# A change to a kernel

A Trainium2 kernel in Tile for eight cores. Each change is traced through the code before it is run; then its result is given, and at the end why.

## The inputs

From the reference program:

~~~python
D_MODEL = 1024
BATCH = 1
SEQ = 256
DEPTH = 2
GRID_W = 64
CTX_LEN = 256
EPS = 1e-6
CONV_CH = 512
CONV_WIDTH = 31
N_HEADS = 8
HEAD_DIM = 64
V_DIM = 2 * HEAD_DIM
QK_W = N_HEADS * 2 * HEAD_DIM
ATTN_W = N_HEADS * V_DIM
Q_BLOCK = 128
ROPE_BASE = 10000.0
POOL_CH = 512
POOL_WINDOWS = (2, 4, 8, 16)
POOL_GROUP = POOL_CH // len(POOL_WINDOWS)
N_BRANCH = 3
D_FF = -(-(8 * D_MODEL) // (3 * 256)) * 256
N_MOD = 6
COL_A = 0
COL_Q = COL_A + 2 * CONV_CH
COL_K = COL_Q + QK_W
COL_V = COL_K + QK_W
COL_P = COL_V + ATTN_W
COL_G = COL_P + POOL_CH
IN_W = COL_G + N_BRANCH * D_MODEL
kernel_name = "hybrid_conv_diffattn_pool_dit_block"
~~~

## The kernel

This version passes the check below. Parts that the changes do not touch are left out, as marked.

~~~python
import math
import numpy as np
import concourse.bass as bass
import concourse.tile as tile
from concourse import mybir
from concourse.masks import make_identity
BF = mybir.dt.bfloat16
F16 = mybir.dt.float16
F32 = mybir.dt.float32
ACT = mybir.ActivationFunctionType
ALU = mybir.AluOpType
AX = mybir.AxisListType
GROUPS = [list(range(8))]
EPS = 1e-6
def input_shard_spec():
    ax = ("core_a", "core_b", "hbm")
    return {"w_out": (None, ax, None), "w_ffn_out": (None, ax, None)}
def _rope_tables():
    pos = np.arange(256)
    row, col = pos // 64, pos % 64
    inv = 10000.0 ** (-np.arange(0, 32, 2, dtype=np.float64) / 32)
    cos = np.zeros((128, 512), np.float32)
# ... lines 23 to 27 left out
        sg = -1.0 if j < 16 else 1.0
# ... lines 29 to 46 left out
def kernel(tc, ins, outs):
# ... lines 48 to 55 left out
    with es:
# ... lines 57 to 60 left out
        sm = es.enter_context(tc.sbuf_pool(name="sm", bufs=3))
        psp = es.enter_context(tc.psum_pool(name="psp", bufs=8))
        def ps(name, shape=(128, 512), dt=F32):
            return psp.tile(list(shape), dt, name=name, tag="ps")
        def exch(dst, src, pattern, kind, stream, sizes=None):
            with tc.collective(replica_groups=GROUPS, shared_outs=[dst], sems=1, stream=stream) as cc:
                (r,) = cc.sems
                inc = cc.remote_dma_broadcast_einops(dst, src, remote_sem=r, sizes=sizes, **{kind: pattern})
                cc.wait_inc(r, inc, acquire=[dst])
        fly = []
        def sl(o, i):
            nc.sync.dma_start(out=o, in_=i)
        def ld(o, i, depth=3):
            d = nc.sync.dma_start(out=o, in_=i)
            if len(fly) >= depth:
                tc.add_manual_dep(d.ins, fly[-depth].ins.name,
                                  mybir.DependencyInfo(mybir.DependencyClass.Sync, mybir.DependencyReason.DATA))
            fly.append(d)
        t1 = cst.tile([16, 128], BF, name="t1")
        nc.sync.dma_start(out=t1[0:8, :], in_=ins["c"][0].rearrange("(k p) -> k p", p=128))
        nc.scalar.dma_start(out=t1[8:16, :], in_=ins["c_ctx"].rearrange("(k p) -> k p", p=128))
        W = [dict(), dict()]
        def win(l, key, cols):
            n = sum(c[1] for c in cols)
            t = wp.tile([128, 8, n], BF, name=f"w_{key}{l}")
            o = 0
            src = ins["w_in"][l].rearrange("(k p) c -> p k c", p=128)
            for base, n_ in cols:
                ld(t[:, :, o:o + n_], src[:, :, bass.ds(pid * n_ + base, n_)])
                o += n_
            W[l][key] = t
        def wmod_a(l):
            t = wp.tile([128, 8, 256], BF, name=f"wma{l}", tag="wma", bufs=1)
            ld(t[:], ins["w_mod"][l].rearrange("(k p) c -> p k c", p=128)[:, :, bass.ds(pid * 256, 256)])
            W[l]["ma"] = t
        def wmod_b(l):
            t = act.tile([128, 8, 512], BF, name=f"wmb{l}", tag="wmb", bufs=1)
            src = ins["w_mod"][l].rearrange("(k p) c -> p k c", p=128)
            for h in range(2):
                ld(t[:, 4 * h:4 * h + 4], src[:, 4 * h:4 * h + 4, bass.ds(pid * 512 + 2048, 512)])
            W[l]["mb"] = t
        def wrest1(l):
            t = wp.tile([128, 4, 128], BF, name=f"w_yc{l}")
            ld(t[:], ins["w_pool_out"][l].rearrange("(g p) c -> p g c", p=128)[:, :, bass.ds(pid * 128, 128)])
            W[l]["yc"] = t
            t = wp.tile([128, 4, 128], BF, name=f"w_pg{l}")
            ld(t[:], ins["w_pool_group"][l].rearrange("g c d -> c g d"))
            W[l]["pg"] = t
            t = wp.tile([128, 4, 128], BF, name=f"w_ya{l}")
            ld(t[:], ins["w_conv_out"][l].rearrange("(q j) c -> q j c", j=4)[:, :, bass.ds(pid * 128, 128)])
            W[l]["ya"] = t
            t = wp.tile([128, 8, 128], BF, name=f"w_yb{l}")
            ld(t[:], ins["w_attn_out"][l].rearrange("(k p) c -> p k c", p=128)[:, :, bass.ds(pid * 128, 128)])
            W[l]["yb"] = t
            t = wp.tile([128, 1024], BF, name=f"w_o{l}")
            ld(t[:], ins["w_out"][l])
            W[l]["o"] = t
        def wffn(l):
            t = wp.tile([128, 2, 8, 352], BF, name=f"w_fi{l}")
            src = ins["w_ffn_in"][l].rearrange("(k p) c -> p k c", p=128)
            for kh in range(2):
                for h in range(2):
                    ld(t[:, h, 4 * kh:4 * kh + 4], src[:, 4 * kh:4 * kh + 4, bass.ds(pid * 352 + 2816 * h, 352)])
            W[l]["fi"] = t
            t = wp.tile([128, 3, 1024], BF, name=f"w_fo{l}")
            ld(t[:, 0:2], ins["w_ffn_out"][l][0:256, :].rearrange("(a p) c -> p a c", p=128))
            ld(t[0:96, 2], ins["w_ffn_out"][l][256:352, :])
            W[l]["fo"] = t
        def wgate(l):
            t = wp.tile([128, 3, 8, 128], BF, name=f"w_g{l}")
            src = ins["w_in"][l].rearrange("(k p) c -> p k c", p=128)
            for i in range(3):
                ld(t[:, i], src[:, :, bass.ds(pid * 128 + 4608 + 1024 * i, 128)])
            W[l]["g"] = t
        xin = {}
        def load_x(s, nm):
            xin[s] = act.tile([128, 2, 1024], BF, name=f"xin_{s}", tag=f"rss{s}", bufs=1)
            nc.scalar.dma_start(out=xin[s][:], in_=ins[nm][0].rearrange("(t p) d -> p t d", p=128))
# ... lines 139 to 142 left out
        t2 = cst.tile([96, 128], BF, name="t2")
        sl(t2[:], ins["b_mod"].rearrange("l (g p) -> (l g) p", p=128))
        t5 = cst.tile([16, 128], BF, name="t5")
        sl(t5[:], ins["g_pre_mix"].rearrange("l (k p) -> (l k) p", p=128))
        win(0, "q", [(1024, 128)])
        t4 = cst.tile([34, 128], BF, name="t4")
# ... lines 149 to 155 left out
        rope = cst.tile([128, 2, 512], F16, name="rope")
# ... lines 157 to 159 left out
        band = cst.tile([128, 2, 256], F16, name="band")
        sl(band[:], band_d[bass.ds(pid, 1), :, :, :].rearrange("o p a t -> p (o a) t"))
        lamr = cst.tile([128, 4, 2, 64], BF, name="lamr")
        for i, nm in enumerate(("lam_q1", "lam_k1", "lam_q2", "lam_k2")):
            sl(lamr[:, i], ins[nm][:, :].unsqueeze(0).to_broadcast([128, 2, 64]))
        t3 = cst.tile([64, 128], BF, name="t3")
        for i, nm in enumerate(("g_post_mix", "g_pre_ffn", "g_post_ffn")):
# ... lines 167 to 171 left out
        for s, nm in (("x", "x"), ("c", "ctx")):
            xown_in[s] = act.tile([32, 1024], BF, name=f"xown_in_{s}", tag=f"ya{s}", bufs=1)
            sl(xown_in[s][:], ins[nm][0][bass.ds(pid * 32, 32), :])
        lnp = cst.tile([128, 2, 2, 4], BF, name="lnp")
        for i, nm in enumerate(("conv_ln_g", "conv_ln_b")):
# ... lines 177 to 190 left out
        id16 = cst.tile([128, 128], F16, name="id16")
        make_identity(nc, id16[:])
        idb = cst.tile([128, 128], BF, name="idb")
        nc.vector.tensor_copy(idb[:], id16[:])
        id32 = cst.tile([128, 128], F32, name="id32")
        m2 = cst.tile([128, 64], F16, name="m2")
        perm = cst.tile([128, 128], F16, name="perm")
        def more_consts():
            nc.vector.tensor_copy(id32[:], id16[:])
            nc.vector.tensor_add(m2[:], id16[:, 0:64], id16[:, 64:128])
            pv, iv = (t[:].rearrange("p (a b c) -> p a b c", b=2, c=16) for t in (perm, id16))
            for b in range(2):
                nc.vector.tensor_copy(pv[:, :, b], iv[:, :, 1 - b])
        ones = cst.tile([128, 1], BF, name="ones")
        nc.gpsimd.memset(ones[:], 1.0)
        ones16 = cst.tile([128, 1], F16, name="ones16")
        nc.gpsimd.memset(ones16[:], 1.0)
        mhalf = cst.tile([128, 2], F32, name="mhalf")
        nc.gpsimd.memset(mhalf[:], -0.5)
        upad = {}
        for s in "xc":
            upad[s] = cst.tile([128, 288], F16, name=f"upad_{s}")
            nc.gpsimd.memset(upad[s][:], 0.0)
        def rsqrt_cols(name, ss, n, scale, parts=128):
            v = sm.tile([128, 2], F32, name=f"v_{name}", tag="rs_v")
            nc.vector.tensor_scalar(out=v[:parts, :n], in0=ss, scalar1=scale, scalar2=EPS, op0=ALU.mult, op1=ALU.add)
            r = sm.tile([128, 2], F32, name=f"r_{name}", tag="rs_r")
            nc.gpsimd.tensor_tensor(r[:parts, :n], v[:parts, :n], mhalf[:parts, :n], op=ALU.pow)
            return r
        cT = ps("cT", (128, 16), BF)
        nc.tensor.transpose(cT[:], t1[:], idb[0:16, 0:16])
        cth = cst.tile([128, 16], F32, name="cth")
        nc.scalar.activation(cth[:], cT[:], ACT.Tanh, scale=0.5)
        chalf = cst.tile([128, 16], F32, name="chalf")
        nc.vector.tensor_scalar(out=chalf[:], in0=cT[:], scalar1=0.5, scalar2=None, op0=ALU.mult)
        sc = cst.tile([128, 2, 8], F16, name="sc")
        nc.vector.scalar_tensor_tensor(out=sc[:].rearrange("p s k -> p (s k)"), in0=cth[:], scalar=1.0, in1=chalf[:], op0=ALU.add, op1=ALU.mult)
        modr = {}
        def mod_part(l, keys, stream):
            n = sum(W[l][key].shape[2] // 128 for key in keys)
            pt = ps(f"mod{keys[0]}{l}", (128, n, 2))
            o = 0
            offs = []
            for key in keys:
                nk_ = W[l][key].shape[2] // 128
                for j in range(nk_):
                    for k in range(8):
                        nc.tensor.matmul(pt[:, o + j], W[l][key][:, k, j * 128:(j + 1) * 128], sc[:, :, k], start=k == 0, stop=k == 7)
                offs.append((key, o, nk_))
                o += nk_
            snd = cst.tile([128, n, 2], F32, name=f"ms{keys[0]}{l}")
            nc.vector.tensor_copy(snd[:], pt[:])
            rcv = cst.tile([128, 8, n, 2], F32, name=f"mr{keys[0]}{l}")
            exch(rcv[:], snd[:], "R p j s -> S p R j s", "repeat", stream)
            for key, o_, nk_ in offs:
                modr[key, l] = rcv[:, :, o_:o_ + nk_]
        bmT = cst.tile([128, 2, 48], F32, name="bmT")
        vT = cst.tile([128, 80], F32, name="vT")
        gain = {nm: vT[:, 16 * i:16 * i + 16].rearrange("p (l k) -> p l k", l=2) for i, nm in enumerate(("pm", "om", "pf", "of"))}
        pscale = vT[:, 64:72].rearrange("p (l g) -> p l g", l=2)
        subg = cst.tile([128, 2], F32, name="subg")
        bgh = cst.tile([128, 6], F32, name="bgh")
        cwT = cst.tile([128, 34], F32, name="cwT")
        lnh = cst.tile([128, 2, 2, 4], F32, name="lnh")
        lam_init = [0.8 - 0.6 * math.exp(-0.3 * l) for l in range(2)]
        nlam = cst.tile([128, 2], F32, name="nlam")
        def vec_first():
            pt = ps("bmTp", (128, 96), BF)
            nc.tensor.transpose(pt[:], t2[:], idb[0:96, 0:96])
            nc.vector.tensor_copy(bmT[:].rearrange("p l g -> p (l g)"), pt[:])
            pt = ps("vTp0", (128, 16), BF)
            nc.tensor.transpose(pt[:], t5[:], idb[0:16, 0:16])
            nc.vector.tensor_copy(vT[:, 0:16], pt[:])
        def vec_conv():
            pt = ps("cwTp", (128, 34), BF)
            nc.tensor.transpose(pt[:], t4[:], idb[0:34, 0:34])
            nc.vector.tensor_copy(cwT[:], pt[:])
        def vec_lam():
            lpr = act.tile([128, 2, 2, 64], F32, name="lpr", tag="fg", bufs=2)
            for i in range(2):
                nc.vector.tensor_tensor(lpr[:, i], lamr[:, 2 * i], lamr[:, 2 * i + 1], op=ALU.mult)
            lsum = cst.tile([128, 2, 2], F32, name="lsum")
            nc.vector.tensor_reduce(out=lsum[:], in_=lpr[:], op=ALU.add, axis=AX.X)
            lexp = cst.tile([128, 2, 2], F32, name="lexp")
            nc.scalar.activation(lexp[:], lsum[:], ACT.Exp)
            nc.vector.tensor_sub(nlam[:], lexp[:, 1], lexp[:, 0])
            for l in range(2):
                nc.vector.tensor_scalar(out=nlam[:, l:l + 1], in0=nlam[:, l:l + 1], scalar1=-lam_init[l], scalar2=None, op0=ALU.add)
        def vec_rest():
            pt = ps("vTp", (128, 64), BF)
            nc.tensor.transpose(pt[:], t3[:], idb[0:64, 0:64])
            nc.vector.tensor_copy(vT[:, 16:80], pt[:])
            nc.vector.tensor_scalar(out=bgh[:], in0=vT[:, 74:80], scalar1=0.5, scalar2=None, op0=ALU.mult)
            for l in range(2):
                nc.vector.tensor_scalar(out=subg[:, l:l + 1], in0=vT[:, 72 + l:73 + l], scalar1=1.0 - lam_init[l], scalar2=None, op0=ALU.mult)
        xT = {}
        sx = {}
        def own(s):
            pt = ps(f"xown_{s}", (128, 8, 32), BF)
            for k in range(8):
                nc.tensor.transpose(pt[:, k], xown_in[s][:, k * 128:(k + 1) * 128], idb[0:32, 0:32])
            xT[s] = cst.tile([128, 8, 32], F32, name=f"xT_{s}")
            nc.scalar.copy(xT[s][:], pt[:])
        D = {}
        PW = {}
        def prep_d(l):
            D[l] = wp.tile([128, 16, 64], F16, name=f"D{l}")
            nc.vector.tensor_tensor(D[l][:], m2[:].unsqueeze(1).to_broadcast([128, 16, 64]),
                                    cwT[:, 16 * l:16 * l + 16].unsqueeze(2).to_broadcast([128, 16, 64]), op=ALU.mult)
        def prep(l):
            pgT = wp.tile([128, 4, 128], BF, name=f"pgT{l}", tag="pgT", bufs=1)
            pt = ps(f"pgTp{l}", (128, 4, 128), BF)
            for g in range(4):
                nc.tensor.transpose(pt[:, g], W[l]["pg"][:, g], idb[:])
            nc.vector.tensor_copy(pgT[:], pt[:])
            ws = wp.tile([128, 4, 128], F16, name=f"wps{l}", tag="wps", bufs=1)
            nc.vector.tensor_tensor(ws[:], W[l]["yc"][:], pscale[:, l].unsqueeze(2).to_broadcast([128, 4, 128]), op=ALU.mult)
            pw = ps(f"pw{l}", (128, 4, 128))
            for g in range(4):
                gt = pgT[:, g].rearrange("p (q j) -> p j q", j=4)
                for j in range(4):
                    nc.tensor.matmul(pw[32 * g:32 * g + 32, j], gt[:, j], ws[:, g], start=True, stop=True,
                                     tile_position=(0, 32 * g))
            PW[l] = wp.tile([128, 4, 128], F16, name=f"PW{l}")
            nc.vector.tensor_copy(PW[l][:], pw[:])
        xhat = {}
        xss = {}
        def norm_a(s):
            ss = sm.tile([128, 2], F32, name=f"ss0{s}", tag="ss0")
            xss[s] = ss
            junk = act.tile([128, 1024], BF, name=f"junk{s}", tag="zn", bufs=1)
            nc.scalar.activation(junk[:], xin[s][:, 0], ACT.Square, accum_out=ss[:, 0:1])
            junk2 = act.tile([128, 1024], BF, name=f"junk2{s}", tag="zt", bufs=1)
            nc.vector.scalar_tensor_tensor(out=junk2[:], in0=xin[s][:, 1], scalar=1.0, in1=xin[s][:, 1], op0=ALU.mult, op1=ALU.mult, accum_out=ss[:, 1:2])
        def norm_b(s):
            r = rsqrt_cols(f"x0{s}", xss[s][:], 2, 1.0 / 1024)
            xhat[s] = act.tile([128, 2, 1024], F16, name=f"xhat{s}", tag=f"rs{s}", bufs=1)
            for t in range(2):
                nc.vector.tensor_scalar(out=xhat[s][:, t], in0=xin[s][:, t], scalar1=r[:, t:t + 1], scalar2=None, op0=ALU.mult)
# ... lines 330 to 337 left out
        def mod_fin_a(l):
            m = cst.tile([128, 16, 2], F32, name=f"mA{l}")
            nc.vector.tensor_tensor(m[:].rearrange("p (r j) s -> p r j s", j=2), modr["ma", l],
                                    bmT[:, l, 0:16].rearrange("p (r j) -> p r j", j=2).unsqueeze(3).to_broadcast([128, 8, 2, 2]), op=ALU.add)
            A = cst.tile([128, 2, 8], F32, name=f"A1_{l}")
            for i in range(2):
                nc.vector.scalar_tensor_tensor(out=A[:, i], in0=m[:, 8:16, i], scalar=1.0, in1=gain["pm"][:, l], op0=ALU.add, op1=ALU.mult)
            for i, s in enumerate("xc"):
                mod[l, s, "A1"] = A[:, i]
                mod[l, s, "B1"] = m[:, 0:8, i]
        def mod_fin_b(l):
            m = cst.tile([128, 32, 2], F32, name=f"mB{l}")
            nc.vector.tensor_tensor(m[:].rearrange("p (r j) s -> p r j s", j=4), modr["mb", l],
                                    bmT[:, l, 16:48].rearrange("p (r j) -> p r j", j=4).unsqueeze(3).to_broadcast([128, 8, 4, 2]), op=ALU.add)
            V = cst.tile([128, 2, 3, 8], F32, name=f"V{l}")
            for i, s in enumerate("xc"):
                nc.vector.tensor_tensor(V[:, i, 0], m[:, 0:8, i], gain["om"][:, l], op=ALU.mult)
                nc.vector.scalar_tensor_tensor(out=V[:, i, 1], in0=m[:, 16:24, i], scalar=1.0, in1=gain["pf"][:, l], op0=ALU.add, op1=ALU.mult)
                nc.vector.tensor_tensor(V[:, i, 2], m[:, 24:32, i], gain["of"][:, l], op=ALU.mult)
                mod[l, s, "G1"] = V[:, i, 0]
                mod[l, s, "A2"] = V[:, i, 1]
                mod[l, s, "G2"] = V[:, i, 2]
                mod[l, s, "B2"] = m[:, 8:16, i]
        hT = {}
        h0p = {}
        for s in "cx":
            hT[s] = act.tile([128, 8, 256], F16, name=f"h0{s}", tag=f"hT{s}", bufs=1)
# ... lines 365 to 372 left out
        for s in "cx":
            for k in range(8):
# ... lines 375 to 378 left out
                else:
                    nc.vector.tensor_scalar(out=hT[s][:, k], in0=src, scalar1=a_, scalar2=b_, op0=ALU.mult, op1=ALU.add)
        def run(g):
            for _ in g:
                pass
# ... lines 384 to 387 left out
        CP = {}
        ZA = {}
        OG = {}
        def mm8(dst, w, h):
            for k in range(8):
                nc.tensor.matmul(dst, w(k), h[:, k], start=k == 0, stop=k == 7)
        def st_k_ctx(l):
            p = ps(f"kc{l}", (128, 256))
            mm8(p[:], lambda k: W[l]["k"][:, k], hT["c"])
            nc.scalar.copy(kT[l][:, 0:256], p[:])
        def st_vp(l, s, on_act):
            off = 0 if s == "c" else 2
            n = 192 if (l == 0 or s == "x") else 128
            p = ps(f"vp{s}{l}", (128, 2, 192))
            for t in range(2):
                for k in range(8):
                    nc.tensor.matmul(p[:, t, 0:n], hT[s][:, k, t * 128:(t + 1) * 128], W[l]["vp"][:, k, 0:n], start=k == 0, stop=k == 7)
            if on_act:
                nc.scalar.copy(vp[l][:, off:off + 2, 0:n], p[:, :, 0:n])
            else:
                nc.vector.tensor_copy(vp[l][:, off:off + 2, 0:n], p[:, :, 0:n])
        for l in range(2):
            kT[l] = act.tile([128, 512], F16, name=f"kT{l}", tag="kT", bufs=2)
            vp[l] = act.tile([128, 4, 192], F16, name=f"vp{l}", tag="vp", bufs=2)
        QK = {}
        def qk_mm(l):
            qk = act.tile([128, 512], F16, name=f"qk16{l}", tag="zq", bufs=1)
            QK[l] = qk
            for key, o in (("q", 0), ("k", 256)):
                p = ps(f"{key}x{l}", (128, 256))
                mm8(p[:], lambda k: W[l][key][:, k], hT["x"])
                nc.scalar.copy(qk[:, o:o + 256], p[:])
        def qk_rope(l):
            qk = QK[l]
            sh = act.tile([128, 512], F16, name=f"qksh{l}", tag="bs", bufs=1)
            qT[l, "x"] = act.tile([128, 256], F16, name=f"qTx{l}", tag="qTx", bufs=1)
            for key, o, dst in (("q", 0, qT[l, "x"][:]), ("k", 256, kT[l][:, 256:512])):
                h = slice(o, o + 256)
                p2 = ps(f"{key}x2{l}", (128, 256))
                nc.tensor.matmul(p2[:], perm[:], qk[:, h], start=True, stop=True)
                nc.vector.tensor_tensor(qk[:, h], qk[:, h], rope[:, 0, h], op=ALU.mult)
                nc.vector.tensor_tensor(sh[:, h], p2[:], rope[:, 1, h], op=ALU.mult)
                nc.vector.tensor_add(dst, qk[:, h], sh[:, h])
        def st_q_ctx(l):
            p = ps(f"qc{l}", (128, 256))
            mm8(p[:], lambda k: W[l]["q"][:, k], hT["c"])
            qT[l, "c"] = act.tile([128, 256], F16, name=f"qTc{l}", tag="qTc", bufs=1)
            nc.scalar.mul(qT[l, "c"][:], p[:], 0.125)
        GL, CS, PO, P, E, S2 = {}, {}, {}, {}, {}, {}
        def cv_glu(l, s):
            p = ps(f"glu{s}{l}", (128, 256))
            mm8(p[:], lambda k: W[l]["glu"][:, k], hT[s])
            th = act.tile([64, 256], F16, name=f"gth{s}{l}", tag="gth", bufs=2)
            nc.scalar.activation(th[:], p[64:128, :], ACT.Tanh, scale=0.5)
            GL[s] = (p, th)
        def cv_u(l, s):
            p, th = GL[s]
            u = upad[s]
            nc.vector.scalar_tensor_tensor(out=u[0:64, 15:271], in0=th[:], scalar=1.0, in1=p[0:64, :], op0=ALU.add, op1=ALU.mult)
            nc.scalar.copy(u[64:128, 14:270], u[0:64, 15:271])
        def cv_pool(l, s):
            CS[s] = act.tile([64, 2, 256], F16, name=f"cps{s}{l}", tag=f"cps{s}", bufs=1)
            pp = ps(f"pool{s}{l}", (64, 256))
            off = 0 if s == "c" else 2
            for t in range(2):
                nc.tensor.matmul(pp[:], vp[l][:, off + t, 128:192], band[:, t], start=t == 0, stop=t == 1)
            nc.vector.tensor_copy(CS[s][:, 1], pp[:])
        def cv_conv(l, s):
            pc = ps(f"conv{s}{l}", (64, 256))
            for j in range(16):
                nc.tensor.matmul(pc[:], D[l][:, j], upad[s][:, 2 * j:2 * j + 256], start=j == 0, stop=j == 15)
            nc.scalar.activation(CS[s][:, 0], pc[:], ACT.Identity, scale=0.5, bias=cwT[0:64, 32 + l:33 + l])
            CP[s] = act.tile([128, 4, 512], F16, name=f"cpr{s}{l}", tag=f"cpr{s}", bufs=1)
            exch(CP[s][:], CS[s][:].rearrange("c b f -> c (b f)"), "R (p j) f -> S (R p) j f", "repeat", "cp" + s, sizes={"j": 4})
        LN = {}
        def ln_stats(l, s):
            z = CP[s][:, :, 0:256]
            zq = act.tile([128, 4, 256], BF, name=f"zq{s}{l}", tag="zq", bufs=1)
            nc.scalar.activation(zq[:], z, ACT.Square)
            st = ps(f"lnst{s}{l}", (128, 2, 2))
            for t in range(2):
                for j in range(4):
                    nc.tensor.matmul(st[:, 0, t:t + 1], CP[s][:, j, t * 128:(t + 1) * 128], ones16[:], start=j == 0, stop=j == 3)
            for t in range(2):
                for j in range(4):
                    nc.tensor.matmul(st[:, 1, t:t + 1], zq[:, j, t * 128:(t + 1) * 128], ones[:], start=j == 0, stop=j == 3)
            LN[s] = st
        def ln_r(l, s):
            st = LN[s]
            mu = sm.tile([128, 2], F32, name=f"mu{s}{l}", tag="mu")
            nc.vector.tensor_scalar(out=mu[:], in0=st[:, 0], scalar1=1.0 / 512, scalar2=None, op0=ALU.mult)
            mu2 = sm.tile([128, 2], F32, name=f"mu2{s}{l}", tag="mu2")
            nc.vector.scalar_tensor_tensor(out=mu2[:], in0=mu[:], scalar=-512.0, in1=mu[:], op0=ALU.mult, op1=ALU.mult)
            var = sm.tile([128, 2], F32, name=f"var{s}{l}", tag="var")
            nc.vector.tensor_add(var[:], mu2[:], st[:, 1])
            nc.vector.tensor_scalar(out=var[:], in0=var[:], scalar1=0.0, scalar2=None, op0=ALU.max)
            r = rsqrt_cols(f"ln{s}{l}", var[:], 2, 1.0 / 512)
            LN[s] = (mu, r)
        def ln_bc(l, s):
            mu, r = LN[s]
            rm = sm.tile([128, 2, 2], F16, name=f"rm{s}{l}", tag="rm")
            nc.vector.tensor_copy(rm[:, 0], r[:])
            nc.vector.tensor_tensor(rm[:, 1], mu[:], r[:], op=ALU.mult)
            bc = ps(f"lnb{s}{l}", (128, 2, 256))
            for t in range(2):
                for a in range(2):
                    nc.tensor.matmul(bc[:, a, t * 128:(t + 1) * 128], rm[:, a, t:t + 1].to_broadcast([128, 128]), id16[:], start=True, stop=True)
            bs = act.tile([128, 2, 256], F16, name=f"bs{s}{l}", tag="bs", bufs=1)
            nc.scalar.copy(bs[:], bc[:])
            LN[s] = bs
        def ln_apply(l, s):
            z, bs = CP[s][:, :, 0:256], LN[s]
            zn = act.tile([128, 4, 256], F16, name=f"zn{s}{l}", tag="zn", bufs=1)
            zt = act.tile([128, 4, 256], F16, name=f"zt{s}{l}", tag="zt", bufs=1)
            ZA[s] = act.tile([128, 4, 256], F16, name=f"za{s}{l}", tag=f"za{s}", bufs=1)
            nc.vector.tensor_tensor(zn[:], z, bs[:, 0].unsqueeze(1).to_broadcast([128, 4, 256]), op=ALU.mult)
            nc.vector.tensor_tensor(zn[:], zn[:], bs[:, 1].unsqueeze(1).to_broadcast([128, 4, 256]), op=ALU.subtract)
            for j in range(4):
                nc.vector.tensor_scalar(out=zn[:, j], in0=zn[:, j], scalar1=lnh[:, 0, l, j:j + 1], scalar2=lnh[:, 1, l, j:j + 1], op0=ALU.mult, op1=ALU.add)
                if j % 2:
                    h = slice(j - 1, j + 1)
                    nc.scalar.activation(zt[:, h], zn[:, h], ACT.Tanh)
            for h in (slice(0, 2), slice(2, 4)):
                nc.vector.scalar_tensor_tensor(out=ZA[s][:, h], in0=zt[:, h], scalar=1.0, in1=zn[:, h], op0=ALU.add, op1=ALU.mult)
        def nkeys(s):
            return 512 if s == "x" else 256
        def at_S(l, s):
            T = nkeys(s)
            PO[s] = ps(f"o{s}{l}", (128, 2, 128))
            for qt in range(2):
                S2[qt] = sm.tile([128, 2], F32, name=f"es{s}{l}{qt}", tag="es")
                for i in range(2):
                    P[qt, i] = ps(f"S{s}{l}{qt}{i}", (128, T))
                    nc.tensor.matmul(P[qt, i][:], qT[l, s][64 * i:64 * i + 64, qt * 128:(qt + 1) * 128], kT[l][64 * i:64 * i + 64, 0:T], start=True, stop=True)
        def at_exp(l, s, qt, i):
            T = nkeys(s)
            nm = sm.tile([128, 1], F32, name=f"nm{s}{l}{qt}{i}", tag="nm", bufs=4)
            nc.vector.tensor_reduce(out=nm[:], in_=P[qt, i][:], op=ALU.max, axis=AX.X, negate=True)
            e = act.tile([128, 512], F16, name=f"E{s}{l}{qt}{i}", tag=f"E{i}", bufs=2)
            nc.scalar.activation(e[:, 0:T], P[qt, i][:], ACT.Exp, bias=nm[:], accum_out=S2[qt][:, i:i + 1])
            E[qt, i] = e
        AM, AT = {}, {}
        def at_a(l, s, qt):
            T = nkeys(s)
            rc = sm.tile([128, 2], F32, name=f"rc{s}{l}{qt}", tag="rc")
            nc.vector.reciprocal(rc[:], S2[qt][:])
            nc.vector.tensor_tensor(rc[:, 1:2], rc[:, 1:2], nlam[:, l:l + 1], op=ALU.mult)
            e1 = E[qt, 1][:, 0:T]
            nc.vector.tensor_scalar(out=e1, in0=e1, scalar1=rc[:, 1:2], scalar2=None, op0=ALU.mult)
            AM[qt] = act.tile([128, 512], F16, name=f"a{s}{l}{qt}", tag="a", bufs=2)
            nc.vector.scalar_tensor_tensor(out=AM[qt][:, 0:T], in0=E[qt, 0][:, 0:T], scalar=rc[:, 0:1], in1=e1, op0=ALU.mult, op1=ALU.add)
        def at_T(l, s, qt):
            nk = nkeys(s) // 128
            pt = ps(f"aT{s}{l}{qt}", (128, nk, 128), F16)
            for k in range(nk):
                nc.tensor.transpose(pt[:, k], AM[qt][:, k * 128:(k + 1) * 128], id16[:])
            AT[qt] = act.tile([128, 4, 128], F16, name=f"aTs{s}{l}{qt}", tag="aT", bufs=2)
            nc.scalar.copy(AT[qt][:, 0:nk], pt[:])
        def at_av(l, s, qt):
            nk = nkeys(s) // 128
            for k in range(nk):
                nc.tensor.matmul(PO[s][:, qt], AT[qt][:, k], vp[l][:, k, 0:128], start=k == 0, stop=k == nk - 1)
        def at_fin(l, s):
            po = PO[s]
            ss = sm.tile([128, 2], F32, name=f"oss{s}{l}", tag="oss")
            junk = act.tile([128, 128], F32, name=f"oj{s}{l}", tag="oj", bufs=1)
            for qt in range(2):
                nc.scalar.activation(junk[:], po[:, qt], ACT.Square, accum_out=ss[:, qt:qt + 1])
            r = rsqrt_cols(f"o{s}{l}", ss[:], 2, 1.0 / 128)
            on = act.tile([128, 2, 128], F16, name=f"on{s}{l}", tag="on", bufs=1)
            for qt in range(2):
                nc.vector.tensor_scalar(out=on[:, qt], in0=po[:, qt], scalar1=r[:, qt:qt + 1], scalar2=None, op0=ALU.mult)
            return on
        def at_send(l, s, on):
            pt = ps(f"oT{s}{l}", (128, 256), F16)
            for qt in range(2):
                nc.tensor.transpose(pt[:, qt * 128:(qt + 1) * 128], on[:, qt], id16[:])
            snd = act.tile([128, 256], F16, name=f"os{s}{l}", tag=f"os{s}", bufs=1)
            nc.scalar.activation(snd[:], pt[:], ACT.Copy, scale=subg[:, l:l + 1])
            OG[s] = act.tile([128, 8, 256], F16, name=f"og{s}{l}", tag=f"og{s}", bufs=1)
            exch(OG[s][:], snd[:], "R p f -> S p R f", "repeat", s)
        def st_gate(l, s, i):
            if i == 0:
                gt_[s] = act.tile([128, 3, 256], F16, name=f"g{s}{l}", tag=f"g{s}", bufs=1)
            p = ps(f"gp{s}{l}{i}", (128, 256))
            mm8(p[:], lambda k: W[l]["g"][:, i, k], hT[s])
            nc.scalar.activation(gt_[s][:, i], p[:], ACT.Tanh, scale=0.5, bias=bgh[:, 3 * l + i:3 * l + i + 1])
        RS = {}
        def rs_out(l, s, nm, mk):
            snd = act.tile([128, 8, 256], F16, name=f"{nm}s{s}{l}", tag=f"rss{s}", bufs=1)
            for b in range(4):
                p = ps(f"{nm}p{s}{l}{b}", (128, 2, 256))
                for kk in range(2):
                    mk(2 * b + kk, p[:, kk])
                if b % 2 == 0:
                    nc.scalar.mul(snd[:, 2 * b:2 * b + 2], p[:], 0.5)
                else:
                    nc.vector.tensor_scalar(out=snd[:, 2 * b:2 * b + 2], in0=p[:], scalar1=0.5, scalar2=None, op0=ALU.mult)
                if b < 3:
                    yield
            RS[s] = act.tile([128, 8, 8, 32], F16, name=f"{nm}r{s}{l}", tag=f"rs{s}", bufs=1)
            exch(RS[s][:], snd[:], "R p k (S t) -> S p R k t", "rearrange", s, sizes={"t": 32})
        M = {}
        def merge_a(l, s):
            pa = ps(f"ya{s}{l}", (128, 512))
            for j in range(4):
                nc.tensor.matmul(pa[:, 0:256], W[l]["ya"][:, j], ZA[s][:, j], start=j == 0, stop=j == 3)
            for j in range(4):
                nc.tensor.matmul(pa[:, 256:512], PW[l][:, j], CP[s][:, j, 256:512], start=j == 0, stop=j == 3)
            g = gt_[s]
            m = act.tile([128, 3, 256], F16, name=f"m{s}{l}", tag=f"m{s}", bufs=1)
            nc.vector.scalar_tensor_tensor(out=m[:, 0], in0=g[:, 0], scalar=1.0, in1=pa[:, 0:256], op0=ALU.add, op1=ALU.mult)
            nc.vector.scalar_tensor_tensor(out=m[:, 2], in0=g[:, 2], scalar=1.0, in1=pa[:, 256:512], op0=ALU.add, op1=ALU.mult)
            nc.vector.tensor_add(m[:, 0], m[:, 0], m[:, 2])
            M[s] = m
        def merge_b(l, s):
            pb = ps(f"yb{s}{l}", (128, 256))
            for k in range(8):
                nc.tensor.matmul(pb[:], W[l]["yb"][:, k], OG[s][:, k], start=k == 0, stop=k == 7)
            m = M[s]
            nc.vector.scalar_tensor_tensor(out=m[:, 1], in0=gt_[s][:, 1], scalar=1.0, in1=pb[:], op0=ALU.add, op1=ALU.mult)
            nc.vector.tensor_add(m[:, 0], m[:, 0], m[:, 1])
            run(rs_out(l, s, "mo", lambda k, d: nc.tensor.matmul(d, W[l]["o"][:, k * 128:(k + 1) * 128], m[:, 0], start=True, stop=True)))
        def bct(v):
            return v.unsqueeze(2).to_broadcast([128, 8, 32])
        def colsum(p, sq):
            for k in range(8):
                nc.tensor.matmul(p, sq[:, k], ones[:], start=k == 0, stop=k == 7)
        def tok_bc(dst, r):
            nc.tensor.matmul(dst, r.to_broadcast([32, 128]), id32[0:32, 0:32], start=True, stop=True)
        def st_sx(name, s):
            sq = act.tile([128, 8, 32], BF, name=f"sqx{name}{s}", tag="sq", bufs=3)
            nc.scalar.activation(sq[:], xT[s][:], ACT.Square)
            p = ps(f"sx{name}{s}", (32, 1))
            colsum(p[:], sq)
            sx[s] = cst.tile([32, 1], F32, name=f"sx{name}{s}")
            nc.vector.tensor_copy(sx[s][:], p[:])
        def st_post(l, s, G, A, B, nm):
            y = ps(f"y{nm}{s}{l}", (128, 8, 32))
            for R in range(8):
                nc.tensor.matmul(y[:].rearrange("p k t -> p (k t)"), id16[:], RS[s][:, R].rearrange("p k t -> p (k t)"), start=R == 0, stop=R == 7)
            sq = act.tile([128, 8, 32], BF, name=f"sqy{nm}{s}{l}", tag="sq", bufs=3)
            nc.scalar.activation(sq[:], y[:], ACT.Square)
            yg = act.tile([128, 8, 32], F32, name=f"yg{nm}{s}{l}", tag=f"ya{s}", bufs=1)
            nc.vector.tensor_tensor(yg[:], y[:], bct(G), op=ALU.mult)
            p = ps(f"cs{nm}{s}{l}", (32, 4))
            if A is not None:
                xy = act.tile([128, 8, 32], BF, name=f"xy{nm}{s}{l}", tag=f"xy{s}", bufs=1)
                sg = act.tile([128, 8, 32], BF, name=f"sqg{nm}{s}{l}", tag="sq", bufs=3)
                nc.scalar.activation(sg[:], yg[:], ACT.Square)
            yield
            colsum(p[:, 0:1], sq)
            r1 = rsqrt_cols(f"y{nm}{s}{l}", p[:, 0:1], 1, 1.0 / 1024, parts=32)
            rb = ps(f"rb{nm}{s}{l}", (128, 2, 32))
            if A is not None:
                nc.vector.scalar_tensor_tensor(out=xy[:], in0=xT[s][:], scalar=2.0, in1=yg[:], op0=ALU.mult, op1=ALU.mult)
                colsum(p[:, 1:2], xy)
                colsum(p[:, 2:3], sg)
                yield
                tok_bc(rb[:, 0], r1[0:32, 0:1])
                v = sm.tile([32, 2], F32, name=f"v3{nm}{s}{l}", tag="v3")
                nc.vector.tensor_copy(v[:, 0:1], p[:, 1:2])
                nc.vector.scalar_tensor_tensor(out=v[:, 1:2], in0=p[:, 2:3], scalar=r1[0:32, 0:1], in1=v[:, 0:1], op0=ALU.mult, op1=ALU.add)
                nc.vector.scalar_tensor_tensor(out=v[:, 1:2], in0=v[:, 1:2], scalar=r1[0:32, 0:1], in1=sx[s][:], op0=ALU.mult, op1=ALU.add)
                nc.vector.tensor_scalar(out=v[:, 1:2], in0=v[:, 1:2], scalar1=0.0, scalar2=None, op0=ALU.max)
                r2 = rsqrt_cols(f"x{nm}{s}{l}", v[:, 1:2], 1, 1.0 / 1024, parts=32)
            else:
                tok_bc(rb[:, 0], r1[0:32, 0:1])
            nc.vector.tensor_tensor(yg[:], yg[:], rb[:, 0].unsqueeze(1).to_broadcast([128, 8, 32]), op=ALU.mult)
            nc.vector.tensor_add(xT[s][:], xT[s][:], yg[:])
            if A is None:
                return
            xa = act.tile([128, 8, 32], F32, name=f"xa{nm}{s}{l}", tag=f"xa{s}", bufs=1)
            nc.vector.tensor_tensor(xa[:], xT[s][:], bct(A), op=ALU.mult)
            yield
            tok_bc(rb[:, 1], r2[0:32, 0:1])
            nc.vector.tensor_tensor(xa[:], xa[:], rb[:, 1].unsqueeze(1).to_broadcast([128, 8, 32]), op=ALU.mult)
            snd = act.tile([128, 8, 32], F16, name=f"hs{nm}{s}{l}", tag=f"hs{s}", bufs=1)
            nc.vector.tensor_tensor(snd[:], xa[:], bct(B), op=ALU.add)
            hT[s] = act.tile([128, 8, 256], F16, name=f"h{nm}{s}{l}", tag=f"hT{s}", bufs=1)
            exch(hT[s][:], snd[:], "R p k t -> S p k (R t)", "repeat", s)
            if (l, nm) != (1, "a"):
                st_sx(f"{nm}{l}", s)
        def st_ffn(l, s):
            a = act.tile([128, 3, 256], F16, name=f"fa{s}{l}", tag=f"fa{s}", bufs=1)
            for c in range(3):
                n = 128 if c < 2 else 96
                p = ps(f"f{s}{l}{c}", (128, 512))
                for h in range(2):
                    mm8(p[0:n, h * 256:(h + 1) * 256], lambda k: W[l]["fi"][:, h, k, c * 128:c * 128 + n], hT[s])
                th = act.tile([128, 256], F16, name=f"fth{s}{l}{c}", tag="fth", bufs=2)
                nc.scalar.activation(th[0:n], p[0:n, 0:256], ACT.Tanh, scale=0.5)
                gg = act.tile([128, 256], F32, name=f"fg{s}{l}{c}", tag="fg", bufs=2)
                nc.vector.scalar_tensor_tensor(out=gg[0:n], in0=th[0:n], scalar=1.0, in1=p[0:n, 0:256], op0=ALU.add, op1=ALU.mult)
                nc.vector.tensor_tensor(a[0:n, c], gg[0:n], p[0:n, 256:512], op=ALU.mult)
                yield
            def mk(k, d):
                for c in range(3):
                    n = 128 if c < 2 else 96
                    nc.tensor.matmul(d, W[l]["fo"][0:n, c, k * 128:(k + 1) * 128], a[0:n, c], start=c == 0, stop=c == 2)
            yield from rs_out(l, s, "fo", mk)
        def post(l, s, nm):
            if nm == "a":
                return st_post(l, s, mod[l, s, "G1"], mod[l, s, "A2"], mod[l, s, "B2"], "a")
            elif l == 0:
                return st_post(l, s, mod[0, s, "G2"], mod[1, s, "A1"], mod[1, s, "B1"], "b")
            return st_post(l, s, mod[1, s, "G2"], None, None, "b")
        def step(g, n=1):
            for _ in range(n):
                next(g, None)
        st_k_ctx(0)
        qk_mm(0)
        st_vp(0, "c", True)
        qk_rope(0)
        vec_conv()
# ... lines 703 to 712 left out
        cv_glu(0, "c")
        at_a(0, "x", 0)
        cv_u(0, "c")
        cv_pool(0, "x")
        cv_conv(0, "x")
        at_T(0, "x", 0)
        at_a(0, "x", 1)
        cv_pool(0, "c")
        cv_conv(0, "c")
        at_av(0, "x", 0)
        at_T(0, "x", 1)
        st_q_ctx(0)
        at_av(0, "x", 1)
        vec_rest()
        nc.vector.tensor_scalar(out=lnh[:], in0=lnp[:], scalar1=0.5, scalar2=None, op0=ALU.mult)
        on = at_fin(0, "x")
        st_gate(0, "x", 0)
        ln_stats(0, "x")
        at_send(0, "x", on)
        ln_r(0, "x")
        at_S(0, "c")
        at_exp(0, "c", 0, 0)
        at_exp(0, "c", 0, 1)
        st_gate(0, "x", 1)
        at_exp(0, "c", 1, 0)
        at_exp(0, "c", 1, 1)
        ln_bc(0, "x")
        st_gate(0, "x", 2)
        at_a(0, "c", 0)
        st_gate(0, "c", 0)
        at_T(0, "c", 0)
        at_a(0, "c", 1)
        mod_part(0, ("mb",), "m")
        ln_apply(0, "x")
        at_av(0, "c", 0)
        at_T(0, "c", 1)
        st_gate(0, "c", 1)
        at_av(0, "c", 1)
        on = at_fin(0, "c")
        prep(0)
        st_gate(0, "c", 2)
        at_send(0, "c", on)
        merge_a(0, "x")
        merge_b(0, "x")
        ln_stats(0, "c")
        for s in "xc":
            own(s)
            st_sx("0", s)
        ln_r(0, "c")
        ln_bc(0, "c")
        ln_apply(0, "c")
        mod_fin_b(0)
        merge_a(0, "c")
        merge_b(0, "c")
        run(post(0, "x", "a"))
        mod_part(1, ("ma", "mb"), "m")
        run(post(0, "c", "a"))
        run(st_ffn(0, "x"))
        mod_fin_a(1)
        mod_fin_b(1)
        fc = st_ffn(0, "c")
        step(fc, 3)
        px = post(0, "x", "b")
        step(px)
        step(fc, 2)
        step(px)
        run(fc)
        run(px)
        prep_d(1)
        prep(1)
# ... lines 783 to 788 left out
        cv_conv(1, "x")
        pc = post(0, "c", "b")
        step(pc)
        st_gate(1, "x", 0)
        step(pc)
        st_gate(1, "x", 1)
        step(pc)
        st_gate(1, "x", 2)
        run(pc)
        st_k_ctx(1)
        at_S(1, "x")
        st_vp(1, "c", True)
        for qt in range(2):
            for i in range(2):
                at_exp(1, "x", qt, i)
        ln_stats(1, "x")
        at_a(1, "x", 0)
        at_T(1, "x", 0)
        at_a(1, "x", 1)
        at_av(1, "x", 0)
        at_T(1, "x", 1)
        at_av(1, "x", 1)
        ln_r(1, "x")
        ln_bc(1, "x")
        on = at_fin(1, "x")
        at_send(1, "x", on)
        ln_apply(1, "x")
        merge_a(1, "x")
        merge_b(1, "x")
        run(post(1, "x", "a"))
        run(st_ffn(1, "x"))
        run(post(1, "x", "b"))
        snd = act.tile([32, 1024], BF, name="osnd", tag="zt", bufs=1)
        for h in range(2):
            pt = ps(f"fin{h}", (32, 512))
            for k in range(4):
                nc.tensor.transpose(pt[:, k * 128:(k + 1) * 128], xT["x"][:, 4 * h + k], id32[:])
            if h == 0:
                nc.scalar.copy(snd[:, 0:512], pt[:])
            else:
                nc.vector.tensor_copy(snd[:, 512:1024], pt[:])
        fin = act.tile([128, 2, 1024], BF, name="fin", tag="hTc", bufs=1)
        exch(fin[:], snd[:], "R (t j) c -> S (R t) j c", "repeat", "x", sizes={"j": 2})
        nc.sync.dma_start(out=out[0].rearrange("(q j) c -> q j c", j=2), in_=fin[:])
~~~

## The check

Each version is built for the chip and then run in the instruction-level simulator with its race detector on. The run must end, and the outputs must be finite and agree with the reference within bounds. A version can fail by a data race, a semaphore race, a deadlock, NaN or inf, wrong values, a read of memory that it has not written, or a refusal by the build. The simulator fills memory that was never written with NaN and refuses most reads of bytes that still belong to an earlier tile. Tile gives a tile its slot at its first write; tiles of one tag take their slots in the order in which the code first writes them, while other ready work may be reordered; a deadlock over slots is found when the kernel is built. The race detector takes semaphore waits and drains, with what follows from them, as order. Queue order serves between TensorE's matmuls and transposes, except in the row-tile case below; on another engine it does not order a compute instruction's write after an earlier compute instruction's read, whatever the distance. It also counts as data races, when nothing orders them, two engines on one PSUM bank and 32-partition quadrant, reads included; two matmuls from different row tiles of one tiling mode into one bank and quadrant; and two Pool instructions in which different Q7 cores both read or both write the same 16 partitions, the cores being counted from each operand's start partition. A wait on an engine's compute instruction covers its earlier compute instructions. Most reads of SBUF or PSUM bytes last written under another tensor's name are refused, padding included.

## Change 1, to the kernel above

~~~diff
--- before.py
+++ after.py
@@ -507,6 +507,9 @@
                 if j % 2:
                     h = slice(j - 1, j + 1)
                     nc.scalar.activation(zt[:, h], zn[:, h], ACT.Tanh)
+            LN[s] = (zn, zt)
+        def ln_za(l, s):
+            zn, zt = LN[s]
             for h in (slice(0, 2), slice(2, 4)):
                 nc.vector.scalar_tensor_tensor(out=ZA[s][:, h], in0=zt[:, h], scalar=1.0, in1=zn[:, h], op0=ALU.add, op1=ALU.mult)
         def nkeys(s):
@@ -554,6 +557,9 @@
             for qt in range(2):
                 nc.scalar.activation(junk[:], po[:, qt], ACT.Square, accum_out=ss[:, qt:qt + 1])
             r = rsqrt_cols(f"o{s}{l}", ss[:], 2, 1.0 / 128)
+            return r
+        def at_norm(l, s, r):
+            po = PO[s]
             on = act.tile([128, 2, 128], F16, name=f"on{s}{l}", tag="on", bufs=1)
             for qt in range(2):
                 nc.vector.tensor_scalar(out=on[:, qt], in0=po[:, qt], scalar1=r[:, qt:qt + 1], scalar2=None, op0=ALU.mult)
@@ -573,10 +579,10 @@
             mm8(p[:], lambda k: W[l]["g"][:, i, k], hT[s])
             nc.scalar.activation(gt_[s][:, i], p[:], ACT.Tanh, scale=0.5, bias=bgh[:, 3 * l + i:3 * l + i + 1])
         RS = {}
-        def rs_out(l, s, nm, mk):
+        def rs_out(l, s, nm, mk, pp=None):
             snd = act.tile([128, 8, 256], F16, name=f"{nm}s{s}{l}", tag=f"rss{s}", bufs=1)
             for b in range(4):
-                p = ps(f"{nm}p{s}{l}{b}", (128, 2, 256))
+                p = pp[b] if pp else ps(f"{nm}p{s}{l}{b}", (128, 2, 256))
                 for kk in range(2):
                     mk(2 * b + kk, p[:, kk])
                 if b % 2 == 0:
@@ -621,52 +627,58 @@
             p = ps(f"sx{name}{s}", (32, 1))
             colsum(p[:], sq)
             sx[s] = cst.tile([32, 1], F32, name=f"sx{name}{s}")
-            nc.vector.tensor_copy(sx[s][:], p[:])
+            nc.vector.tensor_scalar(out=sx[s][:], in0=p[:], scalar1=1.0 / 1024, scalar2=EPS, op0=ALU.mult, op1=ALU.add)
         def st_post(l, s, G, A, B, nm):
+            if A is not None:
+                xa = act.tile([128, 8, 32], F32, name=f"xa{nm}{s}{l}", tag=f"xa{s}", bufs=1)
+                nc.vector.tensor_tensor(xa[:], xT[s][:], bct(A), op=ALU.mult)
             y = ps(f"y{nm}{s}{l}", (128, 8, 32))
             for R in range(8):
                 nc.tensor.matmul(y[:].rearrange("p k t -> p (k t)"), id16[:], RS[s][:, R].rearrange("p k t -> p (k t)"), start=R == 0, stop=R == 7)
             sq = act.tile([128, 8, 32], BF, name=f"sqy{nm}{s}{l}", tag="sq", bufs=3)
-            nc.scalar.activation(sq[:], y[:], ACT.Square)
+            nc.scalar.activation(sq[:], y[:], ACT.Square, scale=1.0 / 32)
             yg = act.tile([128, 8, 32], F32, name=f"yg{nm}{s}{l}", tag=f"ya{s}", bufs=1)
             nc.vector.tensor_tensor(yg[:], y[:], bct(G), op=ALU.mult)
             p = ps(f"cs{nm}{s}{l}", (32, 4))
             if A is not None:
+                sg = act.tile([128, 8, 32], BF, name=f"sqg{nm}{s}{l}", tag="sq", bufs=3)
+                nc.scalar.activation(sg[:], yg[:], ACT.Square, scale=1.0 / 32)
                 xy = act.tile([128, 8, 32], BF, name=f"xy{nm}{s}{l}", tag=f"xy{s}", bufs=1)
-                sg = act.tile([128, 8, 32], BF, name=f"sqg{nm}{s}{l}", tag="sq", bufs=3)
-                nc.scalar.activation(sg[:], yg[:], ACT.Square)
+                ya = act.tile([128, 8, 32], F32, name=f"yA{nm}{s}{l}", tag=f"yA{s}", bufs=1)
             yield
             colsum(p[:, 0:1], sq)
-            r1 = rsqrt_cols(f"y{nm}{s}{l}", p[:, 0:1], 1, 1.0 / 1024, parts=32)
+            v = sm.tile([32, 4], F32, name=f"v3{nm}{s}{l}", tag="v3")
+            nc.vector.tensor_scalar(out=v[:, 0:1], in0=p[:, 0:1], scalar1=EPS, scalar2=None, op0=ALU.add)
+            nc.gpsimd.tensor_tensor(v[:, 1:2], v[:, 0:1], mhalf[0:32, 0:1], op=ALU.pow)
+            r1 = v[:, 1:2]
             rb = ps(f"rb{nm}{s}{l}", (128, 2, 32))
             if A is not None:
-                nc.vector.scalar_tensor_tensor(out=xy[:], in0=xT[s][:], scalar=2.0, in1=yg[:], op0=ALU.mult, op1=ALU.mult)
+                nc.vector.scalar_tensor_tensor(out=xy[:], in0=xT[s][:], scalar=2.0 / 1024, in1=yg[:], op0=ALU.mult, op1=ALU.mult)
+                colsum(p[:, 2:3], sg)
                 colsum(p[:, 1:2], xy)
-                colsum(p[:, 2:3], sg)
+                nc.vector.tensor_tensor(ya[:], yg[:], bct(A), op=ALU.mult)
                 yield
-                tok_bc(rb[:, 0], r1[0:32, 0:1])
-                v = sm.tile([32, 2], F32, name=f"v3{nm}{s}{l}", tag="v3")
-                nc.vector.tensor_copy(v[:, 0:1], p[:, 1:2])
-                nc.vector.scalar_tensor_tensor(out=v[:, 1:2], in0=p[:, 2:3], scalar=r1[0:32, 0:1], in1=v[:, 0:1], op0=ALU.mult, op1=ALU.add)
-                nc.vector.scalar_tensor_tensor(out=v[:, 1:2], in0=v[:, 1:2], scalar=r1[0:32, 0:1], in1=sx[s][:], op0=ALU.mult, op1=ALU.add)
-                nc.vector.tensor_scalar(out=v[:, 1:2], in0=v[:, 1:2], scalar1=0.0, scalar2=None, op0=ALU.max)
-                r2 = rsqrt_cols(f"x{nm}{s}{l}", v[:, 1:2], 1, 1.0 / 1024, parts=32)
+                tok_bc(rb[:, 0], r1)
+                nc.vector.scalar_tensor_tensor(out=v[:, 2:3], in0=p[:, 2:3], scalar=r1, in1=p[:, 1:2], op0=ALU.mult, op1=ALU.add)
+                nc.vector.scalar_tensor_tensor(out=v[:, 2:3], in0=v[:, 2:3], scalar=r1, in1=sx[s][:], op0=ALU.mult, op1=ALU.add)
+                nc.vector.tensor_scalar(out=v[:, 2:3], in0=v[:, 2:3], scalar1=EPS, scalar2=None, op0=ALU.max)
+                nc.gpsimd.tensor_tensor(v[:, 3:4], v[:, 2:3], mhalf[0:32, 0:1], op=ALU.pow)
+                r1b = rb[:, 0].unsqueeze(1).to_broadcast([128, 8, 32])
+                nc.vector.tensor_tensor(ya[:], ya[:], r1b, op=ALU.mult)
+                nc.vector.tensor_add(xa[:], xa[:], ya[:])
+                yield
+                tok_bc(rb[:, 1], v[:, 3:4])
+                nc.vector.tensor_tensor(xa[:], xa[:], rb[:, 1].unsqueeze(1).to_broadcast([128, 8, 32]), op=ALU.mult)
+                snd = act.tile([128, 8, 32], F16, name=f"hs{nm}{s}{l}", tag=f"hs{s}", bufs=1)
+                nc.vector.tensor_tensor(snd[:], xa[:], bct(B), op=ALU.add)
+                hT[s] = act.tile([128, 8, 256], F16, name=f"h{nm}{s}{l}", tag=f"hT{s}", bufs=1)
+                exch(hT[s][:], snd[:], "R p k t -> S p k (R t)", "repeat", s)
             else:
-                tok_bc(rb[:, 0], r1[0:32, 0:1])
-            nc.vector.tensor_tensor(yg[:], yg[:], rb[:, 0].unsqueeze(1).to_broadcast([128, 8, 32]), op=ALU.mult)
+                tok_bc(rb[:, 0], r1)
+                r1b = rb[:, 0].unsqueeze(1).to_broadcast([128, 8, 32])
+            nc.vector.tensor_tensor(yg[:], yg[:], r1b, op=ALU.mult)
             nc.vector.tensor_add(xT[s][:], xT[s][:], yg[:])
-            if A is None:
-                return
-            xa = act.tile([128, 8, 32], F32, name=f"xa{nm}{s}{l}", tag=f"xa{s}", bufs=1)
-            nc.vector.tensor_tensor(xa[:], xT[s][:], bct(A), op=ALU.mult)
-            yield
-            tok_bc(rb[:, 1], r2[0:32, 0:1])
-            nc.vector.tensor_tensor(xa[:], xa[:], rb[:, 1].unsqueeze(1).to_broadcast([128, 8, 32]), op=ALU.mult)
-            snd = act.tile([128, 8, 32], F16, name=f"hs{nm}{s}{l}", tag=f"hs{s}", bufs=1)
-            nc.vector.tensor_tensor(snd[:], xa[:], bct(B), op=ALU.add)
-            hT[s] = act.tile([128, 8, 256], F16, name=f"h{nm}{s}{l}", tag=f"hT{s}", bufs=1)
-            exch(hT[s][:], snd[:], "R p k t -> S p k (R t)", "repeat", s)
-            if (l, nm) != (1, "a"):
+            if A is not None and (l, nm) != (1, "a"):
                 st_sx(f"{nm}{l}", s)
         def st_ffn(l, s):
             a = act.tile([128, 3, 256], F16, name=f"fa{s}{l}", tag=f"fa{s}", bufs=1)
@@ -681,11 +693,18 @@
                 nc.vector.scalar_tensor_tensor(out=gg[0:n], in0=th[0:n], scalar=1.0, in1=p[0:n, 0:256], op0=ALU.add, op1=ALU.mult)
                 nc.vector.tensor_tensor(a[0:n, c], gg[0:n], p[0:n, 256:512], op=ALU.mult)
                 yield
-            def mk(k, d):
-                for c in range(3):
-                    n = 128 if c < 2 else 96
-                    nc.tensor.matmul(d, W[l]["fo"][0:n, c, k * 128:(k + 1) * 128], a[0:n, c], start=c == 0, stop=c == 2)
-            yield from rs_out(l, s, "fo", mk)
+            pp = []
+            for b in range(4):
+                p = ps(f"fop{s}{l}{b}", (128, 2, 256))
+                pp.append(p)
+                for kk in range(2):
+                    for c in range(2):
+                        nc.tensor.matmul(p[:, kk], W[l]["fo"][:, c, (2 * b + kk) * 128:(2 * b + kk + 1) * 128], a[:, c], start=c == 0, stop=False)
+                if b == 1:
+                    yield
+            yield
+            yield from rs_out(l, s, "fo", lambda k, d: nc.tensor.matmul(
+                d, W[l]["fo"][0:96, 2, k * 128:(k + 1) * 128], a[0:96, 2], start=False, stop=True), pp)
         def post(l, s, nm):
             if nm == "a":
                 return st_post(l, s, mod[l, s, "G1"], mod[l, s, "A2"], mod[l, s, "B2"], "a")
@@ -725,8 +744,13 @@
         at_av(0, "x", 1)
         vec_rest()
         nc.vector.tensor_scalar(out=lnh[:], in0=lnp[:], scalar1=0.5, scalar2=None, op0=ALU.mult)
-        on = at_fin(0, "x")
+        r = at_fin(0, "x")
+        for t in "xc":
+            own(t)
+            st_sx("0", t)
+        prep(0)
         st_gate(0, "x", 0)
+        on = at_norm(0, "x", r)
         ln_stats(0, "x")
         at_send(0, "x", on)
         ln_r(0, "x")
@@ -737,64 +761,68 @@
         at_exp(0, "c", 1, 0)
         at_exp(0, "c", 1, 1)
         ln_bc(0, "x")
+        at_a(0, "c", 0)
+        at_a(0, "c", 1)
         st_gate(0, "x", 2)
-        at_a(0, "c", 0)
+        at_T(0, "c", 0)
+        at_T(0, "c", 1)
+        at_av(0, "c", 0)
+        at_av(0, "c", 1)
+        r = at_fin(0, "c")
+        ln_apply(0, "x")
         st_gate(0, "c", 0)
-        at_T(0, "c", 0)
-        at_a(0, "c", 1)
-        mod_part(0, ("mb",), "m")
-        ln_apply(0, "x")
-        at_av(0, "c", 0)
-        at_T(0, "c", 1)
-        st_gate(0, "c", 1)
-        at_av(0, "c", 1)
-        on = at_fin(0, "c")
-        prep(0)
-        st_gate(0, "c", 2)
+        ln_za(0, "x")
+        on = at_norm(0, "c", r)
         at_send(0, "c", on)
         merge_a(0, "x")
         merge_b(0, "x")
+        st_gate(0, "c", 1)
         ln_stats(0, "c")
-        for s in "xc":
-            own(s)
-            st_sx("0", s)
+        mod_part(0, ("mb",), "m")
+        st_gate(0, "c", 2)
         ln_r(0, "c")
         ln_bc(0, "c")
         ln_apply(0, "c")
-        mod_fin_b(0)
+        ln_za(0, "c")
         merge_a(0, "c")
         merge_b(0, "c")
+        mod_fin_b(0)
         run(post(0, "x", "a"))
         mod_part(1, ("ma", "mb"), "m")
         run(post(0, "c", "a"))
-        run(st_ffn(0, "x"))
+        fx = st_ffn(0, "x")
+        step(fx, 2)
+        prep_d(1)
+        step(fx)
+        prep(1)
+        run(fx)
         mod_fin_a(1)
         mod_fin_b(1)
         fc = st_ffn(0, "c")
         step(fc, 3)
         px = post(0, "x", "b")
         step(px)
-        step(fc, 2)
+        step(fc)
+        step(px)
+        step(fc)
         step(px)
         run(fc)
         run(px)
-        prep_d(1)
-        prep(1)
         qk_mm(1)
         qk_rope(1)
         st_vp(1, "x", False)
         cv_glu(1, "x")
         cv_u(1, "x")
         cv_pool(1, "x")
+        pc = post(0, "c", "b")
+        step(pc)
         cv_conv(1, "x")
-        pc = post(0, "c", "b")
         step(pc)
         st_gate(1, "x", 0)
         step(pc)
         st_gate(1, "x", 1)
-        step(pc)
+        run(pc)
         st_gate(1, "x", 2)
-        run(pc)
         st_k_ctx(1)
         at_S(1, "x")
         st_vp(1, "c", True)
@@ -808,11 +836,13 @@
         at_av(1, "x", 0)
         at_T(1, "x", 1)
         at_av(1, "x", 1)
+        r = at_fin(1, "x")
         ln_r(1, "x")
+        on = at_norm(1, "x", r)
+        at_send(1, "x", on)
         ln_bc(1, "x")
-        on = at_fin(1, "x")
-        at_send(1, "x", on)
         ln_apply(1, "x")
+        ln_za(1, "x")
         merge_a(1, "x")
         merge_b(1, "x")
         run(post(1, "x", "a"))
~~~

### Trace

1. The hunks in order, what each alters.
 - `ln_apply` is split: a new `ln_za(l, s)` takes `LN[s] = (zn, zt)` and writes `ZA[s]`. Tags `zn`, `zt`, `za{s}`.
 - `at_fin` now returns `r`; the new `at_norm` reads PSUM `PO[s]` and writes `on`. Tags `rs_v`, `rs_r`, `on`.
 - `rs_out` takes `pp`, a list of four PSUM tiles already written.
 - `st_sx` applies scale and EPS. `st_post` moves `xa` ahead of `y`, adds `ya` (tag `yA{s}`), widens `v` to [32, 4], scales the squares by 1/32, and replaces the copy of `p[:, 1:2]` by a direct read.
 - `st_ffn` issues the c = 0, 1 matmuls for all four `fop` banks, and c = 2 later inside `rs_out`.
 - The schedule changes: `own`, `st_sx`, `prep`, `prep_d`, `mod_part`, the gates, and the steps of `fx`, `fc`, `px`, `pc`.

2. `ln_za`. Does any tile of tag `zn` or `zt` get written between `ln_apply(0, "x")` and `ln_za(0, "x")`? Only `st_gate(0, "c", 0)` lies between, with tag `gc` and a PSUM tile. `LN["x"]` is last set to `(zn, zt)` by `ln_apply` itself, and `ln_stats(0, "c")` writes `LN["c"]`. In the other two places `ln_za` follows at once. The split closes.

3. `at_norm`. `rs_r` has `bufs=3`. Between `at_fin(0, "x")` and its `at_norm` stand `own`, `st_sx`, `prep` and one gate, and none calls `rsqrt_cols`. For layer 1 `ln_r(1, "x")` makes one more `r`, so two live at once, within three. `PO["x"]` stays in one bank during `prep`; the other tiles there are short-lived. In the (0, "c") attention both `at_a` calls precede both `at_T` calls: `a`, `aT` and `E{i}` each have two buffers, and `es` has three. Closed by those counts.

4. Moving `own` and `prep(0)` earlier. `own` reads `xown_in`, loaded with `sl` earlier; `prep(0)` reads `pscale`, whose columns `vT[:, 64:72]` are written by `vT[:, 16:80]` in `vec_rest()`, called just before. `xown_in` uses tag `ya{s}`, and the next tile of that tag is `yg`, which comes later. `wrest1` is in view and supplies `W[l]["yc"]` and `W[l]["pg"]`. No read precedes its writer here.

5. `st_post` arithmetic. Squares scaled by 1/32 become divided by 1024; `xy` carries 2/1024; `sx` is sum/1024 + EPS. Then v = (sg·r1 + xy)·r1 + sx, floored at EPS, matches the old variance plus EPS. `xa = xT·A` plus `yg·A·r1` equals (xT + yg·r1)·A. `xa` reads `xT` before `nc.vector.tensor_add(xT[s][:], xT[s][:], yg[:])`, which is what the identity needs. The formula is equivalent.

6. `st_post` operands. `nc.vector.scalar_tensor_tensor(out=v[:, 2:3], in0=p[:, 2:3], scalar=r1, in1=p[:, 1:2], ...)`: where do the two inputs live? `p = ps(f"cs...")` is PSUM, so both tensor inputs are PSUM. The removed line `nc.vector.tensor_copy(v[:, 0:1], p[:, 1:2])` had put one of them in SBUF. The Trainium skill's PSUM page states that a VectorE instruction may take at most one tensor input from PSUM, and that the second is read as zeros without an error. So the cross term 2·x·y would be dropped from the variance, or else a build check could stop the kernel; that page names no such check. This is a fault in every `st_post` with `A`. The Pool `pow` writes column 1 of `v` from column 0, same partitions, ordered by Tile's semaphores; that part is legal.

7. `st_ffn` accumulation. Each tile is `ps(..., (128, 2, 256))` in F32: 2·256·4 = 2048 bytes, exactly one bank. The loop for b = 0 issues:
 - kk = 0, c = 0 with `start=True`, columns 0–255; kk = 0, c = 1 with `start=False`, adds;
 - kk = 1, c = 0 with `start=True`, columns 256–511; kk = 1, c = 1 adds.
 All carry `stop=False`, so the group of kk = 0 is still open when kk = 1 starts. In the old `mk` all three c finished before the next kk began.

8. What does the second `start=True` do to kk = 0? The Trainium skill's PSUM page says the first-matmul flag clears the written-bits over the whole 2 KiB bank in the quadrants written, not only over the output columns, and leaves the data. Both outputs cover 128 partitions, hence all four quadrants. After b = 0: bits of columns 0–255 are clear with partial sums still present; bits of columns 256–511 are set.

9. The finishing matmul in `rs_out` is `d, W[l]["fo"][0:96, 2, ...], a[0:96, 2], start=False, stop=True`. For kk = 0 the bits are clear, so it overwrites: the result is only the c = 2 product over 96 of this core's 352 rows. For kk = 1 the bits are set, and it adds correctly. The same holds for b = 1 (k = 2 against 3) and b = 3 (k = 6 against 7). So k = 0, 2, 4, 6, half of the output channel blocks, lose the first 256 rows of the contraction on every core.

10. Could the order of issue save it? The kk = 1 start has to follow the kk = 0 start and precede the finishing matmul in the written order on TensorE, and the finishing matmul comes after the `yield`. TensorE runs matmuls in program order. If Tile moved the kk = 0 finishing matmul before the kk = 1 start it would work, but the code writes all four banks' starts first and accesses to one bank of one tile keep their order. The loss stands.

11. Slots for `fc` with `px`. After `step(fc)` twice, four `fop` banks are held; `cs` and `rb` add two, so six of eight. Then `run(fc)` evacuates them. For `fx` nothing interleaves inside the four-bank span, and `prep(1)` runs before the first `fop`. No slot cycle appears. The fill of PSUM is no matter, because the overwritten columns hold finite products.

12. Remaining schedule. `pc` now has three yields: `step`, `step`, `step`, then `run(pc)`, which completes the exchange before `st_k_ctx(1)`. `prep_d(1)` needs `cwT` and `m2`, both long written. `mod_part(0, ("mb",), "m")` still precedes `mod_fin_b(0)`, which precedes `run(post(0, "x", "a"))`. The new `yA` tags add two tiles of 1 KiB per partition, small growth.

13. Weighing. On a chip the written-bits loss of steps 7 to 9 is certain, gives finite numbers, and hits both layers' feed-forward output for x; after normalisation and the G2 gain it changes half the channels of the residual branch. The double PSUM input of step 6 also bends values if it runs, and could be refused earlier by the build, which no printed line decides. The forecast is wrong values, with a refusal as the nearest alternative.

Verdict before the run: it gives wrong values (chance of passing: 3 in 100).

### Result

The version was refused by the build.

~~~text
ValueError: I-1179: both tensor inputs of this Vector instruction are in PSUM, and the engine takes the second as zeros. Copy one of them to SBUF first
I-1179 was traced at kernel.py:769
~~~

## Why change 1 failed

Another version passed the same check. Against the failing version (the hunks that bear on the fault; one other is left out):

~~~diff
--- before.py
+++ after.py
@@ -647,19 +647,20 @@
                 ya = act.tile([128, 8, 32], F32, name=f"yA{nm}{s}{l}", tag=f"yA{s}", bufs=1)
             yield
             colsum(p[:, 0:1], sq)
-            v = sm.tile([32, 4], F32, name=f"v3{nm}{s}{l}", tag="v3")
+            v = sm.tile([32, 5], F32, name=f"v3{nm}{s}{l}", tag="v3")
             nc.vector.tensor_scalar(out=v[:, 0:1], in0=p[:, 0:1], scalar1=EPS, scalar2=None, op0=ALU.add)
             nc.gpsimd.tensor_tensor(v[:, 1:2], v[:, 0:1], mhalf[0:32, 0:1], op=ALU.pow)
             r1 = v[:, 1:2]
             rb = ps(f"rb{nm}{s}{l}", (128, 2, 32))
             if A is not None:
                 nc.vector.scalar_tensor_tensor(out=xy[:], in0=xT[s][:], scalar=2.0 / 1024, in1=yg[:], op0=ALU.mult, op1=ALU.mult)
+                colsum(p[:, 1:2], xy)
                 colsum(p[:, 2:3], sg)
-                colsum(p[:, 1:2], xy)
+                nc.vector.tensor_copy(v[:, 4:5], p[:, 1:2])
                 nc.vector.tensor_tensor(ya[:], yg[:], bct(A), op=ALU.mult)
                 yield
                 tok_bc(rb[:, 0], r1)
-                nc.vector.scalar_tensor_tensor(out=v[:, 2:3], in0=p[:, 2:3], scalar=r1, in1=p[:, 1:2], op0=ALU.mult, op1=ALU.add)
+                nc.vector.scalar_tensor_tensor(out=v[:, 2:3], in0=p[:, 2:3], scalar=r1, in1=v[:, 4:5], op0=ALU.mult, op1=ALU.add)
                 nc.vector.scalar_tensor_tensor(out=v[:, 2:3], in0=v[:, 2:3], scalar=r1, in1=sx[s][:], op0=ALU.mult, op1=ALU.add)
                 nc.vector.tensor_scalar(out=v[:, 2:3], in0=v[:, 2:3], scalar1=EPS, scalar2=None, op0=ALU.max)
                 nc.gpsimd.tensor_tensor(v[:, 3:4], v[:, 2:3], mhalf[0:32, 0:1], op=ALU.pow)
~~~

The message names a Vector instruction with both tensor inputs in PSUM. The line is the new one in `st_post`: `nc.vector.scalar_tensor_tensor(out=v[:, 2:3], in0=p[:, 2:3], scalar=r1, in1=p[:, 1:2], op0=ALU.mult, op1=ALU.add)`. The message gives an id and a source line, 769, which does not follow the diff's numbering, where this line is 662. The match rests on the code: the kernel before the change was built, every changed line is printed, and among the changed Vector instructions only this one has such a pair. `p = ps(f"cs{nm}{s}{l}", (32, 4))` comes from the PSUM pool, so `in0` and `in1` are two columns of one PSUM tile. `scalar=r1` lies in SBUF and is a pointer scalar, which does not count.

In the kernel before the change, `nc.vector.tensor_copy(v[:, 0:1], p[:, 1:2])` moved the cross term to SBUF first. The change dropped that copy.

The deciding rule is in the message and also on the Trainium skill's PSUM page: at most one tensor input from PSUM, the second being read as zeros. The page says no error is reported; the builder here does refuse it.

The repair widens `v` to five columns, adds `nc.vector.tensor_copy(v[:, 4:5], p[:, 1:2])` and reads `in1=v[:, 4:5]`. That cures the operand fault. Swapping the two `colsum` calls is not needed for it.

On a chip. The build refuses this version, so no program exists and nothing reaches a chip.

The trace in hindsight. Step 6 found the cause and quoted the line. Step 13 went wrong in ranking: it put the loss of steps 7 to 9 first and left the refusal as "which no printed line decides". It was held the likelier case that a rule broken without an error on the chip would also get past the build. Step 13 also says that the loss changes half the channels of the residual branch after normalisation; the per-token factor `r1` is taken from a sum over all eight blocks, so the other half would be scaled wrongly too. A build check comes before any value is computed, and the check's text lists a refusal by the build among the failures. That this builder tests the rule was not printed before the run; the illegal operand was.

The second fault of steps 7 to 9 is supported by the zero-region rule cited in step 8, but it was not run. On a chip a start of `c == 0 and kk == 0` would cure the loss: that leaves one clear per bank, so the first kk = 1 matmul finds clear bits and overwrites. The hunk printed above does not touch these matmuls, so it does not show how the passing version avoids the fault.

Step 4 says `wrest1` is in view, which is right. Step 12 counts three yields in `pc`, also right: the first and the two within the `A` branch. Its "now" misleads, since the old `st_post` had three on that path as well.

To carry over. When a change removes a copy out of PSUM, list the memory of both tensor inputs of each Vector instruction that read the copy; two in PSUM is an illegal pair and is met at build, ahead of any fault in the values.
